# A change to a kernel

A Trainium2 kernel in Tile. Each change is traced through the code before it is run; then its result is given, and at the end why.

## The inputs

From the reference program:

~~~python
D_MODEL = 1024
BATCH = 1
SEQ = 512
DEPTH = 4
N_MIXERS = 3
CHUNK = 64
NORM_EPS = 1e-6
RET_HEADS = 4
RET_QK_DIM = D_MODEL // RET_HEADS
RET_V_DIM = 2 * D_MODEL // RET_HEADS
RET_IN = 2 * RET_HEADS * RET_QK_DIM + 2 * RET_HEADS * RET_V_DIM
ROPE_BASE = 10000.0
CONV_WIDTH = 31
GLA_HEADS = 4
GLA_K_DIM = D_MODEL // 2 // GLA_HEADS
GLA_V_DIM = D_MODEL // GLA_HEADS
GLA_IN = 2 * GLA_HEADS * GLA_K_DIM + 2 * GLA_HEADS * GLA_V_DIM
GLA_GATE_RANK = 16
GLA_GATE_NORMALIZER = 16.0
D_FF = 4 * D_MODEL
N_RET = (DEPTH + 2) // 3
N_CONV = (DEPTH + 1) // 3
N_GLA = DEPTH // 3
F32 = jnp.float32
kernel_name = "hybrid_retention_conformer_gla_encoder"
~~~

The reference program's inputs, by name, type and shape:

~~~text
x: float32 [1, 512, 1024]
positions: int32 [1, 512]
norm_gains: float32 [4, 4, 1024]
ret_w_in: float32 [2, 1024, 6144]
ret_decay_logit: float32 [2, 2, 4]
ret_w_out: float32 [2, 2048, 1024]
conv_w_in: float32 [1, 1024, 2048]
conv_b_in: float32 [1, 2048]
conv_w_dw: float32 [1, 31, 1024]
conv_b_dw: float32 [1, 1024]
conv_ln_gain: float32 [1, 1024]
conv_ln_bias: float32 [1, 1024]
conv_w_out: float32 [1, 1024, 1024]
conv_b_out: float32 [1, 1024]
gla_w_in: float32 [1, 1024, 3072]
gla_gate_w1: float32 [1, 2, 1024, 16]
gla_gate_w2: float32 [1, 2, 16, 512]
gla_gate_b: float32 [1, 2, 512]
gla_norm_gain: float32 [1, 256]
gla_w_out: float32 [1, 1024, 1024]
mlp_w_up: float32 [4, 1024, 4096]
mlp_w_down: float32 [4, 4096, 1024]
~~~

## The kernel

This version passes the check below. Parts that the changes do not touch are left out, as marked.

~~~python
from contextlib import ExitStack
import numpy as np
import concourse.bass as bass
import concourse.tile as tile
from concourse import mybir
from concourse._compat import with_exitstack
F32 = mybir.dt.float32
F32R = mybir.dt.float32r
I32 = mybir.dt.int32
U8 = mybir.dt.uint8
AF = mybir.ActivationFunctionType
ALU = mybir.AluOpType
# ... lines 13 to 16 left out
P = 128
T = 512
D = 1024
KD = D // P
DEPTH = 4
EPS = 1e-6
HEADS = 4
# ... lines 24 to 26 left out
HALVES = ((0, T // 2), (T // 2, T))
# ... lines 28 to 46 left out
def _pieces(n):
    from fractions import Fraction
    rest = Fraction(INV_2PI)
# ... lines 50 to 60 left out
class Panel:
    def __init__(self, hi, lo):
        self.hi, self.lo = hi, lo
        self.w = 8 * P // len(hi)
    def blk(self, i, w=P):
        t, a = divmod(i * w, self.w)
        return self.hi[t][:, a:a + w], self.lo[t][:, a:a + w]
class Stream:
    def __init__(self, K, src, ahead):
        self.K, self.src, self.ahead = K, src, ahead
        self.n = src.shape[0]
        self.ready, self.loaded, self.at = [], 0, 0
        self.aside = {}
    def ring(self):
        K = self.K
        return [[K.wp.tile([P, 8 * P], F32R, name=n, tag=n, bufs=K.wbufs)] for n in ("whi", "wlo")]
    def prep(self, parts=1):
        if self.loaded >= self.n:
            return []
        K = self.K
        nc = K.nc
        i = self.loaded
        self.loaded += 1
        raw = K.wp.tile([P, 8 * P], F32, name="wraw", tag="wraw", bufs=3)
        hi, lo = self.aside.pop(i, self.ring)()
        pan = Panel(hi, lo)
        self.ready.append(pan)
        def load(a, b):
            nc.sync.dma_start(raw[:, a:b], self.src[i][:, a:b])
        def split(a, b):
            for c in range(a, b, min(pan.w, b - a)):
                d = c + min(pan.w, b - a)
                t, o = divmod(c, pan.w)
                h, l = (x[t][:, o:o + d - c] for x in (hi, lo))
                nc.scalar.activation(h, raw[:, c:d], AF.Copy)
                nc.vector.tensor_tensor(l, raw[:, c:d], h.bitcast(F32), ALU.subtract)
        if parts == 1:
            load(0, 8 * P)
            split(0, 8 * P)
        else:
            w = 8 * P // parts
            return [(lambda a=a: load(a, a + w), lambda a=a: split(a, a + w)) for a in range(0, 8 * P, w)]
    def next(self, ahead=None):
        ahead = self.ahead if ahead is None else ahead
        while len(self.ready) < 1 + ahead and self.loaded < self.n:
            self.prep()
        self.at += 1
        return self.ready.pop(0)
    def keep(self, first, allocs):
        for i, fn in enumerate(allocs):
            self.aside[self.at + first + i] = fn
    def fill(self, n):
        while len(self.ready) < n and self.loaded < self.n:
            self.prep()
    def group(self, n, ahead=0):
        self.fill(n + ahead)
        self.at += n
        out, self.ready = self.ready[:n], self.ready[n:]
        return out
def _spare(pool, tag, bufs, w=8 * P):
    def alloc():
        return [[pool.tile([P, w], F32R, name=f"w{tag}", tag=tag, bufs=bufs) for _ in range(8 * P // w)] for _ in range(2)]
    return alloc
class Sums:
# ... lines 125 to 151 stand in the diff
        ps = K.st() if ps is None else ps
        K.nc.tensor.matmul(ps[:, a:b], lhsT=self.ones, rhs=self.acc[:, a:b], start=True, stop=True)
        return ps
class Close:
    def __init__(self, K, layer, which, nxt, late=False):
        self.K, self.layer, self.which, self.nxt, self.late = K, layer, which, nxt, late
        self.ys = [None] * KD
        self.sum = self.r = None
    def y(self, n):
        if self.ys[n] is None:
            self.ys[n] = self.K.hp.tile([P, T], F32, name="y", tag="y", bufs=KD)
        return self.ys[n]
    def first(self, n, ps):
        self.K.nc.scalar.activation(self.y(n), ps, AF.Copy)
    def add(self, n, ps, c=(0, T)):
        a, b = c
        y = self.ys[n][:, a:b]
        self.K.nc.vector.tensor_tensor(y, y, ps[:, a:b], ALU.add)
    def done(self, n, c=(0, T)):
        if self.sum is None:
            self.sum = Sums(self.K, self.K.ones[D])
        self.sum.add(self.ys[n][:, c[0]:c[1]], c)
    def half(self, c):
        K, nc = self.K, self.K.nc
        a, b = c
        if self.r is None:
            self.r = K.rp.tile([P, T], F32, name="ro", tag="ro", bufs=1)
            if self.nxt is not None:
                K.X = K.new_x()
        K.rsqrt(self.r, self.sum.mean(c), c)
        ts = {}
        with K.tc.manual_schedule(engines={DVE}):
            for k in range(KD + 2):
                if k < KD:
                    ts[k] = K.tmp()
                    nc.vector.scalar_tensor_tensor(ts[k][:, a:b], self.ys[k][:, a:b], K.gain(self.layer, self.which, k), self.r[:, a:b], ALU.mult, ALU.mult)
                if 1 <= k <= KD:
                    hk = K.h[k - 1][:, a:b]
                    nc.vector.tensor_tensor(hk, hk, ts[k - 1][:, a:b], ALU.add)
                    if self.nxt is None:
                        nc.sync.dma_start(K.out[(k - 1) * P:k * P, a:b], hk)
                    else:
                        K.split_hi(K.X[k - 1], hk, c, K.gain(*self.nxt, k - 1))
                if k >= 2 and self.nxt is not None:
                    K.split_lo(K.X[k - 2], K.h[k - 2][:, a:b], c, K.gain(*self.nxt, k - 2))
            if b == T and self.late:
                K.norm_sums()
class Kern:
# ... lines 200 to 206 left out
        self.wp = pool("wp")
        self.hp = pool("hp")
        self.tp = pool("tp")
        self.rp = pool("rp")
        self.pp = pool("pp", space=PSUM)
# ... lines 212 to 219 left out
        self.W = Stream(self, wst, 3)
# ... lines 221 to 230 left out
    def after(self, us, fn):
        self.later.append([us, fn])
    def tick(self, us):
        for e in self.later:
            e[0] -= us
        while self.later and self.later[0][0] <= 0:
            self.later.pop(0)[1]()
    def flush(self):
        while self.later:
            self.later.pop(0)[1]()
    def col(self, name, i=0):
        c = _COLS[name] + i
        return self.cst[:, c:c + 1]
    def gain(self, layer, which, i):
        return self.col("gain", (layer * 4 + which) * KD + i)
    def tmp(self):
        return self.tp.tile([P, T], F32, name="tmp", tag="tmp", bufs=4)
    def sq(self, w):
        t, a = self.sqs
        if a + w > T:
            t, a = self.tp.tile([P, T], F32, name="sq", tag="sq", bufs=2), 0
        self.sqs = t, a + w
        return t[:, a:a + w]
    def ps(self):
        return self.pp.tile([P, T], F32, name="ps", tag="ps", bufs=7)
    def st(self):
        return self.pp.tile([P, T], F32, name="st", tag="st", bufs=1)
    def pair(self, pool, tag, bufs, w=T):
        hi = pool.tile([P, w], F32R, name=f"{tag}h", tag=tag, bufs=bufs)
        lo = pool.tile([P, w], F32R, name=f"{tag}l", tag=tag, bufs=bufs)
        return hi, lo
    def split_hi(self, pr, src, c=(0, T), scale=None):
        hi = pr[0][:, c[0]:c[1]]
# ... lines 264 to 267 left out
    def split_lo(self, pr, src, c=(0, T), scale=None):
        hi, lo = pr[0][:, c[0]:c[1]].bitcast(F32), pr[1][:, c[0]:c[1]]
# ... lines 270 to 273 left out
    def split(self, pr, src, c=(0, T), scale=None):
        self.split_hi(pr, src, c, scale)
        self.split_lo(pr, src, c, scale)
    def mm3(self, out, A, B, start, stop):
        mm = self.nc.tensor.matmul
        mm(out, lhsT=A[0], rhs=B[0], start=start, stop=False)
        mm(out, lhsT=A[0], rhs=B[1], start=False, stop=False)
        mm(out, lhsT=A[1], rhs=B[0], start=False, stop=stop)
        self.tick(3 * (out.shape[-1] / 2400 + 0.0025))
# ... lines 283 to 296 left out
    def cut(self, X, c):
        return X[0][:, c[0]:c[1]], X[1][:, c[0]:c[1]]
    def new_x(self):
        return [self.pair(self.hp, "x", 2 * KD) for _ in range(KD)]
    def first_norm(self):
        nc = self.nc
        self.X = self.new_x()
        pieces = []
        with self.tc.manual_schedule(engines={ACT, DVE}):
            nc.scalar.preload_act_table_set("natural_log_exp_and_others")
            for k in range(KD):
                t = self.hp.tile([P, T], F32, name="h", tag="h", bufs=KD)
                self.h.append(t)
                if k % 2 == 0:
                    pieces += self.W.prep(2)
                nc.sync.dma_start(t, self.xT[k * P:(k + 1) * P, :])
                pieces[k][0]()
                self.split(self.X[k], t, scale=self.gain(0, 0, k))
                pieces[k][1]()
        g = DEPTH * 4 * KD
        nc.sync.dma_start(self.cst[:, g:], self.cst_src[:, g:])
    def norm_sums(self):
        self.hsum = Sums(self, self.ones[D])
        for a, b in HALVES:
            for k in range(KD):
                self.hsum.add(self.h[k][:, a:b], (a, b))
    def norm(self, us, then):
        if self.hsum is None:
            self.norm_sums()
        s, self.hsum = self.hsum, None
        self.r, self.waiting = None, []
        def finish():
            self.r = self.rp.tile([P, T], F32, name="rx", tag="rx", bufs=1)
            self.rsqrt(self.r, s.mean((0, T)))
            then()
        self.after(us, finish)
    def when(self, fn):
        if self.waiting is None:
            fn()
        else:
            self.waiting.append(fn)
    def release(self):
        fns, self.waiting = self.waiting, None
        for fn in fns:
            fn()
    def lead(self, n, evac, then=None, us=11.0):
        pan = self.W.group(n)
        pss = [self.ps() for _ in range(n)]
        for c in HALVES:
            for k in range(KD):
                for i in range(n):
                    self.mm3(pss[i][:, c[0]:c[1]], pan[i].blk(k), self.cut(self.X[k], c), k == 0, k == KD - 1)
            self.flush()
        self.W.fill(self.wbufs - n)
        def rest():
            for i in range(n):
                evac(i, pss[i], (0, T))
            self.release()
            if then is not None:
                self.after(2.5, then)
        self.norm(us, rest)
    def proj(self, X=None, ks=KD):
        X = self.X if X is None else X
        p = self.W.next()
        ps = self.ps()
        for k in range(ks):
# ... lines 363 to 369 stand in the diff
                K = len(group[0][1])
# ... lines 371 to 380 stand in the diff
        with self.tc.tile_pool(name="mlp", bufs=1) as mp:
            self.W.keep(FB * 2 * KD - 4, [_spare(mp, "w", 8)] * 4)
            for b in range(FB):
                act = [self.pair(mp, "act", 2 * KD) for _ in range(KD)]
                def up(n, ps, c):
                    lo, hi = c
                    t = self.tmp()
                    nc.vector.scalar_tensor_tensor(t[:, lo:hi], ps[:, lo:hi], 0.0, self.r[:, lo:hi], ALU.max, ALU.mult)
                    nc.scalar.activation(t[:, lo:hi], t[:, lo:hi], AF.Square)
                    self.split(act[n], t[:, lo:hi], c)
                n0 = 0
# ... lines 392 to 394 left out
                for n in range(n0, KD):
                    ps = self.proj()
                    self.when(lambda n=n, ps=ps: up(n, ps, (0, T)))
                def down(n, ps, c):
                    if b == 0:
                        close.first(n, ps)
                    else:
                        close.add(n, ps, c)
                n1 = KD - 4 if b == FB - 1 else KD
                for n in range(n1):
                    down(n, self.proj(act), (0, T))
                    if b == FB - 1:
                        close.done(n)
                if n1 < KD:
                    pan = self.W.group(4, 4)
                    self.trail([([pan[i].blk(k) for k in range(KD)], act, n1 + i) for i in range(4)], down, close)
    def angles(self, pool, tag, bufs, cos, sin):
# ... lines 412 to 417 left out
        nc.vector.tensor_scalar(ang, ang, self.col("inv_freq"), None, ALU.mult)
        ahi = new("ahi", F32R)
        alo = new("alo")
        nc.scalar.activation(ahi, ang, AF.Copy)
        nc.vector.tensor_tensor(alo, ang, ahi.bitcast(F32), ALU.subtract)
        acc, k, f = new("acc"), new("k"), new("f")
        def wrap(dst, src):
            nc.vector.tensor_scalar(k, src, MAGIC, None, ALU.add)
            nc.vector.tensor_scalar(k, k, MAGIC, None, ALU.subtract)
            nc.vector.tensor_tensor(dst, src, k, ALU.subtract)
# ... lines 428 to 430 left out
        for part, nbig, nall in ((ahi.bitcast(F32), 3, 5), (alo, 2, 4)):
            for i in range(nall):
                if i < nbig:
                    po.tensor_scalar(k, part, TURN[i], MAGIC, ALU.mult, ALU.add)
                    po.tensor_scalar(k, k, 1.0, -MAGIC, ALU.mult, ALU.add)
                    po.tensor_scalar(f, part, TURN[i], 0.0, ALU.mult, ALU.add)
# ... lines 437 to 454 left out
    def retention(self, layer, j, close):
        nc = self.nc
        with self.tc.tile_pool(name="ret", bufs=1) as rp:
# ... lines 458 to 470 left out
            rcol = rp.tile([P, HEADS], F32, name="rcol")
# ... lines 472 to 481 left out
            def values(h):
                pan = self.W.group(4)
                v = []
                pss = [self.ps() for _ in range(4)]
                start = layer == 0 and h == 0
                def rest():
                    for t in range(4):
                        v.append(self.pair(rp, "v", 8))
                        self.split(v[t], pss[t], scale=rcol[:, t:t + 1])
# ... lines 491 to 524 left out
            def gates():
                g = []
                for f in range(4):
                    ps = self.proj()
                    g.append(rp.tile([P, T], F32, name="o", tag="o", bufs=4))
                    nc.vector.tensor_tensor(g[f], ps, self.r, ALU.mult)
                    nc.scalar.activation(g[f], g[f], AF.Silu)
                return g
            def gated(o):
                og = []
                for f in range(4):
                    ps = self.proj()
                    t = self.tmp()
                    nc.vector.tensor_tensor(t, ps, self.r, ALU.mult)
                    nc.scalar.activation(t, t, AF.Silu)
                    nc.vector.tensor_tensor(o[f], o[f], t, ALU.mult)
                    og.append(self.pair(rp, "po", 8))
                    self.split(og[f], o[f])
                return og
# ... lines 544 to 552 left out
            def decay(h):
                if h == 0:
                    log_decays()
                E = rp.tile([P, EW], F32, name="E", tag="E", bufs=1)
# ... lines 557 to 560 left out
            def scores(q, k, E):
                ps4 = []
                for s in range(4):
                    ps = self.ps()
                    for i in range(2):
                        self.mm3(ps, self.cut(k[i], (s * P, (s + 1) * P)), q[i], i == 0, i == 1)
                    ps4.append(ps)
                pr = []
                for s in range(4):
                    t = self.tmp()
                    o = 384 - s * P
                    nc.vector.scalar_tensor_tensor(t, ps4[s], 1.0 / 16.0, E[:, o:o + T], ALU.mult, ALU.mult)
                    p = self.pair(rp, "po", 8)
                    self.split(p, t)
                    pr.append(p)
                return pr
            def attend(v, pr, g=None):
                pss = [self.ps() for _ in range(4)]
                for s in range(4):
                    for f in range(4):
                        self.mm3(pss[f], self.cut(v[s], (f * P, (f + 1) * P)), pr[s], s == 0, s == 3)
                s2 = Sums(self, self.ones[512])
                o = []
                for f in range(4):
                    s2.add(pss[f], (0, T))
                    if g is None:
                        o.append(rp.tile([P, T], F32, name="o", tag="o", bufs=4))
                        nc.scalar.activation(o[f], pss[f], AF.Copy)
                    else:
                        o.append(g[f])
                        nc.vector.tensor_tensor(o[f], pss[f], g[f], ALU.mult)
                og = []
                def finish():
                    ro = self.rp.tile([P, T], F32, name="ro", tag="ro", bufs=1)
                    self.rsqrt(ro, s2.mean((0, T)))
                    for f in range(4):
                        nc.vector.tensor_tensor(o[f], o[f], ro, ALU.mult)
                        if g is not None:
                            og.append(self.pair(rp, "po", 8))
                            self.split(og[f], o[f])
                self.after(3.0, finish)
                return o if g is None else og
            def project(h, og):
                for m in range(4):
                    p = self.W.next()
                    for i in range(2):
                        ps = self.ps()
                        for k in range(4):
                            self.mm3(ps, p.blk(4 * i + k), og[k], k == 0, k == 3)
                        if h == 0:
                            close.first(2 * m + i, ps)
                        else:
                            close.add(2 * m + i, ps)
            og = None
            self.W.keep(60, [_spare(rp, t, 8, T) for t in ("qk", "qk", "v", "v")])
            for h in range(HEADS):
                v = values(h)
                q, k = rotated()
                E = decay(h)
# ... lines 620 to 623 left out
                pr = scores(q, k, E)
                og = attend(v, pr, g) if h == 0 else gated(attend(v, pr))
            pan = self.W.group(4, 4)
            tiles = [([pan[n // 2].blk(4 * (n % 2) + k) for k in range(4)], og, n) for n in range(KD)]
            self.trail(tiles, close.add, close, self.side)
    def conv(self, layer, close):
        nc = self.nc
        with self.tc.tile_pool(name="conv", bufs=1) as op:
            self.W.keep(3 * KD - 4, [_spare(op, "w", 8)] * 4)
            with self.tc.tile_pool(name="taps", bufs=1) as cp:
# ... lines 634 to 639 left out
                def inp(n, ps, c):
                    i, gate = n // 2, n % 2 == 0
                    lo, hi = c
# ... lines 643 to 686 left out
                        o = co[i] if n == 0 else cp.tile([P, T], F32, name="pr", tag="pr", bufs=3)
# ... lines 688 to 717 left out
                def pair(i):
                    for n in (2 * i, 2 * i + 1):
                        ps = self.proj()
                        self.when(lambda n=n, ps=ps: inp(n, ps, (0, T)))
# ... lines 722 to 750 left out
            with self.tc.tile_pool(name="outp", bufs=1) as zp:
                Z = [self.pair(zp, "z", 2 * KD) for _ in range(KD)]
                rs = self.rp.tile([P, T], F32, name="ro", tag="ro", bufs=1)
                var = self.tmp()
                mu = msum.mean((0, T), self.ps())
                sq = vsum.mean((0, T))
                seed = self.tmp()
                with self.tc.manual_schedule(engines={ACT, DVE}):
# ... lines 759 to 767 left out
                    def finish(i, c):
# ... lines 769 to 772 left out
                    for c in HALVES:
                        first = c[0] == 0
# ... lines 775 to 778 left out
                        for i in range(KD + 1):
                            if i < KD:
# ... lines 781 to 783 left out
                                elif first:
                                    less_mean(i + 2 - KD, HALVES[1])
                            if i > 0:
                                self.split_lo(Z[i - 1], co[i - 1][:, c[0]:c[1]], c)
                            if first and i == 3:
                                self.rsqrt_newton(rs, var, seed, HALVES[1])
                def outp(n, ps, c):
                    lo, hi = c
                    nc.vector.tensor_scalar(close.y(n)[:, lo:hi], ps[:, lo:hi], self.col("conv_b_out", n), None, ALU.add)
                pan = self.W.group(4)
                pss = [self.ps() for _ in range(4)]
                for c in HALVES:
                    for k in range(KD):
                        for i in range(4):
                            self.mm3(pss[i][:, c[0]:c[1]], pan[i].blk(k), self.cut(Z[k], c), k == 0, k == KD - 1)
                for i in range(4):
                    outp(i, pss[i], (0, T))
                    close.done(i)
                pan = self.W.group(4, 4)
                self.trail([([pan[i].blk(k) for k in range(KD)], Z, 4 + i) for i in range(4)], outp, close)
    def gla(self, layer, close):
        nc = self.nc
        NB = T // P
        G16 = 1.0 / 16.0
        with self.tc.tile_pool(name="gla", bufs=1) as gp:
            reset = gp.tile([P, T], F32, name="reset")
            nc.gpsimd.memset(reset, 1.0)
            nc.gpsimd.memset(reset.rearrange("p (b t) -> p b t", t=P)[:, :, 0:1], 0.0)
            diff = gp.tile([P, P], I32, name="diff", tag="qd", bufs=2)
            nc.gpsimd.iota(diff, pattern=[[-1, P]], base=0, channel_multiplier=1)
            later = gp.tile([P, P], U8, name="later")
            nc.gpsimd.tensor_scalar(later, diff, 0, None, ALU.is_gt)
            rcol = gp.tile([P, NB], F32, name="rcol")
            def tokens():
                st = self.st()
                for t in range(NB):
                    nc.tensor.matmul(st[:, t:t + 1], lhsT=self.r[:, t * P:(t + 1) * P], rhs=self.onecol, start=True, stop=True)
                nc.vector.tensor_copy(rcol, st[:, :NB])
            u1 = self.pair(gp, "og", 8)
            q, k = [None] * HEADS, [None] * HEADS
            def plain(dst, ps, c, scale, tag, bufs):
                lo, hi = c
                if dst[0][dst[1]] is None:
                    dst[0][dst[1]] = gp.tile([P, T], F32, name=tag, tag=tag, bufs=bufs)
                t = dst[0][dst[1]]
                if scale is None:
                    nc.vector.tensor_tensor(t[:, lo:hi], ps[:, lo:hi], self.r[:, lo:hi], ALU.mult)
                else:
                    nc.vector.scalar_tensor_tensor(t[:, lo:hi], ps[:, lo:hi], scale, self.r[:, lo:hi], ALU.mult, ALU.mult)
                return t
            SC = float(P) ** -0.5
            def first(i, ps, c):
                if i == 0:
                    t = self.tmp()
                    nc.vector.tensor_tensor(t[:, c[0]:c[1]], ps[:, c[0]:c[1]], self.r[:, c[0]:c[1]], ALU.mult)
                    self.split(u1, t[:, c[0]:c[1]], c)
                elif i == 1:
                    plain((q, 0), ps, c, SC, "q", 1)
# ... lines 842 to 856 stand in the diff
            def log_gates(h):
                nc.scalar.preload_act_table_set("natural_log_exp_and_others")
                for d in range(2):
                    ln[d] = self.tmp()
                    nc.scalar.activation(ln[d], cum[h, d], AF.Abs)
                    nc.scalar.activation(ln[d], ln[d], AF.Exp, scale=-1.0)
                    nc.scalar.activation(ln[d], ln[d], AF.Ln, bias=1.0)
            tots = {}
            def sums(h):
                for d in range(2):
                    c, l = cum[h, d], ln[d]
                    nc.vector.scalar_tensor_tensor(l, c, 0.0, l, ALU.min, ALU.subtract)
                    nc.vector.tensor_tensor_scan(c, reset, l, 0.0, ALU.mult, ALU.add)
                    tots[h, d] = gp.tile([P, NB], F32, name="tot", tag="tot", bufs=4)
# ... lines 871 to 873 left out
            def decays(h):
                ops[h] = []
                for d in range(2):
                    c, tot = cum[h, d], tots[h, d]
                    qd = gp.tile([P, T], F32, name="qd", tag="qd", bufs=2)
                    kd = gp.tile([P, T], F32, name="kd", tag="kd", bufs=2)
                    ks = gp.tile([P, 3 * P], F32, name="ks", tag="ks", bufs=2)
                    qs = gp.tile([P, 6 * P], F32, name="qs", tag="qs", bufs=2)
                    D = gp.tile([P, NB + 1], F32, name="D", tag="D", bufs=2)
                    nc.vector.tensor_tensor(blocks(qd), blocks(c), c[:, P // 2 - 1::P].unsqueeze(2).to_broadcast([P, NB, P]), ALU.subtract)
                    far = ks if d == 0 else qs[:, :3 * P]
                    nc.vector.tensor_tensor(blocks(far), tot[:, :3].unsqueeze(2).to_broadcast([P, 3, P]), blocks(c[:, :3 * P]), ALU.subtract)
                    ops[h].append((qd, kd, qs, ks, D, tot, far))
            def exps(h):
                nc.scalar.preload_act_table_set("natural_log_exp_and_others")
                for d in range(2):
                    qd, kd, qs, ks, D, tot, far = ops[h][d]
                    sgn = 1.0 if d == 0 else -1.0
                    near = qs[:, :3 * P] if d == 0 else ks
                    nc.scalar.activation(D[:, :NB], tot, AF.Exp, scale=G16)
                    nc.scalar.activation(kd, qd, AF.Exp, scale=-sgn * G16)
                    nc.scalar.activation(qd, qd, AF.Exp, scale=sgn * G16)
                    nc.scalar.activation(far, far, AF.Exp, scale=G16)
                    nc.scalar.activation(near, cum[h, d][:, P:], AF.Exp, scale=G16)
            def operands(h):
                mul = lambda o, a, b: nc.vector.tensor_tensor(o, a, b, ALU.mult)
                for d in range(2):
                    qd, kd, qs, ks, D, _, _ = ops[h][d]
                    mul(qd, q[h], qd)
                    mul(kd, k[h], kd)
                    nc.vector.tensor_tensor(D[:, NB:], D[:, 1:2], D[:, 2:3], ALU.mult)
                    at = lambda t, i: t[:, i * P:(i + 1) * P]
                    def put(o, tgt, i, by=None):
                        if by is None:
# ... lines 908 to 910 left out
                    if d == 0:
                        mul(ks, k[h][:, :3 * P], ks)
                        put(5, 3, 2)
                        put(3, 2, 1)
                        put(4, 3, 2, 2)
                        put(0, 1, 0)
                        put(1, 2, 1, 1)
                        put(2, 3, 2, NB)
                    else:
                        mul(ks, k[h][:, P:], ks)
                        put(5, 0, 0)
                        put(3, 0, 0, 1)
                        put(4, 1, 1)
                        put(0, 0, 0, NB)
# ... lines 925 to 937 stand in the diff
                    mm(blk(ps, s), lhsT=blk(kdf, s), rhs=blk(qdf, s), start=True, stop=True)
                    if s < 3:
                        a, n = ((0, 3), (3, 2), (5, 1))[s]
                        mm(ps[:, (s + 1) * P:], lhsT=blk(ksf, s), rhs=qsf[:, a * P:(a + n) * P], start=True, stop=True)
# ... lines 942 to 994 stand in the diff
                    ps = self.proj()
                    g.append(gp.tile([P, T], F32, name="o", tag="o", bufs=2))
# ... lines 997 to 1013 stand in the diff
                    for i in range(4):
                        ps = self.ps()
                        for kk in range(2):
                            self.mm3(ps, p.blk(2 * i + kk), og[kk], kk == 0, kk == 1)
                        if h == 0:
                            close.first(4 * m + i, ps)
                        else:
                            close.add(4 * m + i, ps)
            def following(h):
# ... lines 1023 to 1062 stand in the diff
                tiles.append((b, ogs[-2] + ogs[-1], n))
            self.trail(tiles, close.add, close, self.side)
    def run(self):
# ... lines 1066 to 1071 stand in the diff
            kind, j = layer % 3, layer // 3
            close = Close(self, layer, 1, (layer, 2), True)
            if kind == 0:
                self.retention(layer, j, close)
            elif kind == 1:
                self.conv(layer, close)
            else:
                self.gla(layer, close)
            last = layer + 1 == DEPTH
            self.mlp(Close(self, layer, 3, None if last else (layer + 1, 0), not last and (layer + 1) % 3 == 0))
        self.flush()
@with_exitstack
def kernel_body(ctx: ExitStack, tc: tile.TileContext, xT: bass.AP, pos: bass.AP, cst: bass.AP, wst: bass.AP, out: bass.AP):
    Kern(ctx, tc, xT, pos, cst, wst, out).run()
def _feat(W, n):
    return W[:, n * P:(n + 1) * P].reshape(KD, P, P).transpose(1, 0, 2).reshape(P, 8 * P)
def _retention_panels(w_in, w_out):
    qk, vd = D, 2 * D
    def values(h):
        c = 2 * qk + h * T
        return [w_in[2 * i * P:2 * (i + 1) * P, c:c + T].reshape(2, P, T).transpose(1, 0, 2).reshape(P, 8 * P) for i in range(4)]
    def heads(h):
        return [_feat(w_in[:, o:o + qk], 2 * h + i) for o in (0, qk) for i in range(2)]
    def gates(h, fs):
        return [_feat(w_in[:, 2 * qk + vd:], 4 * h + f) for f in fs]
    def outs(h, ms):
        r = w_out[h * T:(h + 1) * T]
        return [r[:, 2 * m * P:2 * (m + 1) * P].reshape(4, P, 2, P).transpose(1, 2, 0, 3).reshape(P, 8 * P) for m in ms]
    out = []
    for h in range(HEADS):
        out += values(h) + heads(h)
        if h > 0:
            out += outs(h - 1, range(4))
        out += gates(h, range(4))
    return out + outs(HEADS - 1, range(4))
# ... lines 1107 to 1111 left out
def _gla_panels(w_in, w1, w2, w_out):
# ... lines 1113 to 1115 left out
    R = w1.shape[2]
    for d in range(2):
        w1p[:, 32 * d:32 * d + R] = w1[d]
        w2p[32 * d:32 * d + R, d] = w2[d]
    q = lambda h: _feat(w_in, h)
    k = lambda h: _feat(w_in[:, kd:], h)
    g = lambda i: _feat(w_in[:, 2 * kd + vd:], i)
    def values(h):
        c = 2 * kd + 2 * P * h
        return [w_in[4 * i * P:4 * (i + 1) * P, c:c + 2 * P].reshape(4, P, 2 * P).transpose(1, 0, 2).reshape(P, 8 * P) for i in range(2)]
    def outs(h):
        r = w_out[2 * P * h:2 * P * (h + 1)]
# ... lines 1128 to 1138 stand in the diff
    out = []
    for b in range(4):
        out += [_feat(w_up, KD * b + n) for n in range(KD)]
        out += [_feat(w_down[b * D:(b + 1) * D], n) for n in range(KD)]
    return out
def _per_feature(a):
    return a.reshape(-1, P).T
def kernel(**inputs):
    import concourse.bacc as bacc
    from concourse.bass_utils import run_bass_kernel_spmd
    a = {k: np.asarray(v) for k, v in inputs.items()}
    f32 = np.float32
    xT = np.ascontiguousarray(a["x"][0].T)
    pos = np.ascontiguousarray(np.broadcast_to(a["positions"][0], (P, T)))
    half = P
    inv = (np.float64(10000.0) ** (-np.arange(half, dtype=np.float64) / half)).astype(f32)
    parts = [
# ... lines 1156 to 1162 left out
        _per_feature(a["gla_gate_b"][0]),
        _per_feature(a["gla_norm_gain"][0]),
        np.broadcast_to(a["ret_decay_logit"].reshape(1, -1), (P, 2 * 2 * HEADS)),
# ... lines 1166 to 1170 left out
    for layer in range(DEPTH):
# ... lines 1172 to 1174 left out
        elif kind == 1:
# ... lines 1176 to 1182 left out
    for name, arr in (("xT", xT), ("pos", pos), ("cst", cst), ("wst", wst)):
        arrays[f"in_{name}_dram"] = arr
        args.append(nc.dram_tensor(f"in_{name}_dram", arr.shape, mybir.dt.from_np(arr.dtype), kind="ExternalInput").ap())
    args.append(nc.dram_tensor("out_0_dram", (D, T), F32, kind="ExternalOutput").ap())
# ... lines 1187 to 1190 left out
~~~

## The check

Each version is built for the chip and then run in the instruction-level simulator with its race detector on. The run must end, and the outputs must be finite and agree with the reference within bounds. A version can fail by a data race, a semaphore race, a deadlock, NaN or inf, wrong values, a read of memory that it has not written, or a refusal by the build. The simulator fills memory that was never written with NaN and refuses most reads of bytes that still belong to an earlier tile. Tile gives a tile its slot at its first write; tiles of one tag take their slots in the order in which the code first writes them, while other ready work may be reordered; a deadlock over slots is found when the kernel is built.

## Change 1, to the kernel above

~~~diff
--- before.py
+++ after.py
@@ -125,27 +125,22 @@
     def __init__(self, K, ones):
         self.K, self.ones = K, ones
         self.acc = K.rp.tile([P, T], F32, name="acc", tag="acc", bufs=2)
-        self.seen = {}
+        self.seen = []
     def add(self, src, c, square=True, scale=1.0):
         K = self.K
         nc = K.nc
         a, b = c
-        first = [h for h in HALVES if a <= h[0] and h[1] <= b and not self.seen.get(h)]
-        if square:
-            if first:
-                nc.scalar.activation(self.acc[:, a:b], src, AF.Square, scale=scale)
-            else:
-                t = K.sq(b - a)
-                nc.scalar.activation(t, src, AF.Square, scale=scale)
-                nc.vector.tensor_tensor(self.acc[:, a:b], self.acc[:, a:b], t, ALU.add)
+        first = not any(lo <= a and b <= hi for lo, hi in self.seen)
+        self.seen.append(c)
+        acc = self.acc[:, a:b]
+        if first:
+            nc.scalar.activation(acc, src, AF.Square if square else AF.Copy, scale=scale)
+        elif square:
+            t = K.sq(b - a)
+            nc.scalar.activation(t, src, AF.Square, scale=scale)
+            nc.vector.tensor_tensor(acc, acc, t, ALU.add)
         else:
-            if first:
-                nc.scalar.activation(self.acc[:, a:b], src, AF.Copy)
-            else:
-                nc.vector.tensor_tensor(self.acc[:, a:b], self.acc[:, a:b], src, ALU.add)
-        for h in HALVES:
-            if a <= h[0] and h[1] <= b:
-                self.seen[h] = True
+            nc.vector.tensor_tensor(acc, acc, src, ALU.add)
     def mean(self, c, ps=None):
         K = self.K
         a, b = c
@@ -363,7 +358,8 @@
             self.mm3(ps, p.blk(k), X[k], k == 0, k == ks - 1)
         return ps
     def trail(self, tiles, evac, close, side=1):
-        for c in HALVES:
+        pieces = HALVES if close.nxt is not None else self.ends
+        for c in pieces:
             n0 = side if c[0] == 0 else 1
             for group in [tiles[:n0]] + [[t] for t in tiles[n0:]]:
                 pss = [self.ps() for _ in group]
@@ -371,10 +367,12 @@
                 for k in range(K):
                     for ps, (blocks, X, _) in zip(pss, group):
                         self.mm3(ps[:, c[0]:c[1]], blocks[k], self.cut(X[k], c), k == 0, k == K - 1)
+                if len(group) > 1:
+                    self.W.fill(4)
                 for ps, (_, _, n) in zip(pss, group):
                     evac(n, ps, c)
                     close.done(n, c)
-            self.after(3.0 if c[0] == 0 else 5.0, lambda c=c: close.half(c))
+            self.after(5.0 if c[1] == T else 2.5, lambda c=c: close.half(c))
     def mlp(self, close):
         nc = self.nc
         FB = 4
@@ -842,15 +840,16 @@
                 elif i == 2:
                     plain((k, 0), ps, c, None, "k", 1)
             cum = {}
-            def logits():
-                p = self.W.next()
-                for h in range(HEADS):
-                    for d in range(2):
-                        ps = self.ps()
-                        self.mm3(ps, p.blk(d * HEADS + h), u1, True, True)
-                        c = gp.tile([P, T], F32, name="c", tag="c", bufs=8)
-                        nc.scalar.activation(c, ps, AF.Identity, bias=self.col("gla_gate_b", d * HEADS + h))
-                        cum[h, d] = c
+            def logits(p, h):
+                for d in range(2):
+                    ps = self.ps()
+                    self.mm3(ps, p.blk(d * HEADS + h), u1, True, True)
+                    c = cum[h, d] = gp.tile([P, T], F32, name="c", tag="c01" if h < 2 else "c23", bufs=4)
+                    b = self.col("gla_gate_b", d * HEADS + h)
+                    if h == 0:
+                        nc.scalar.activation(c, ps, AF.Identity, bias=b)
+                    else:
+                        nc.vector.tensor_scalar(c, ps, b, None, ALU.add)
             def blocks(t):
                 return t.rearrange("p (b t) -> p b t", t=P)
             ln, ops = {}, {}
@@ -925,13 +924,14 @@
                         put(1, 1, 1, 2)
                         put(2, 2, 2)
                     ops[h][d] = qd, kd, qs, ks
-            def scores(dec):
+            def scores(h):
                 mm = nc.tensor.matmul
-                (qdf, kdf, qsf, ksf), (qdb, kdb, qsb, ksb) = dec[0], dec[1]
+                (qdf, kdf, qsf, ksf), (qdb, kdb, qsb, ksb) = ops[h]
                 blk = lambda t, i: t[:, i * P:(i + 1) * P]
                 pd = self.ps()
                 for s in range(NB):
                     mm(blk(pd, s), lhsT=blk(kdb, s), rhs=blk(qdb, s), start=True, stop=True)
+                self.tick(0.9)
                 pr = []
                 for s in range(NB):
                     ps = self.ps()
@@ -942,53 +942,78 @@
                     if s > 0:
                         a, n = ((5, 1), (3, 2), (0, 3))[s - 1]
                         mm(ps[:, :s * P], lhsT=blk(ksb, s - 1), rhs=qsb[:, a * P:(a + n) * P], start=True, stop=True)
+                    self.tick(0.9)
                     t = self.tmp()
                     nc.scalar.activation(t, ps, AF.Copy)
                     nc.vector.copy_predicated(blk(t, s), later, blk(pd, s))
-                    p = self.pair(gp, "p", 4)
+                    p = self.pair(gp, "og", 8) if (h, s) == (0, 3) else self.pair(gp, "p" if s < 2 else "c23" if h + 1 == HEADS else "c01", 4)
                     self.split(p, t)
                     pr.append(p)
                 return pr
-            def values():
-                pan = self.W.group(2)
+            def values(h):
+                pan = self.W.group(2, 3)
                 pss = [self.ps() for _ in range(NB)]
+                v = []
+                def evac(t):
+                    if h != 1:
+                        v.append(self.pair(gp, "v", 8, 2 * P))
+                    elif t % 2 == 0:
+                        w = self.pair(gp, "og", 8)
+                        v.extend([self.cut(w, (0, 2 * P)), self.cut(w, (2 * P, T))])
+                    self.split(v[t], pss[t][:, :2 * P], (0, 2 * P), rcol[:, t:t + 1])
                 for half in ((0, 1), (2, 3)):
                     for kk in range(KD):
                         wb = pan[kk // 4].blk(kk % 4, 2 * P)
                         for t in half:
                             self.mm3(pss[t][:, :2 * P], self.cut(self.X[kk], (t * P, (t + 1) * P)), wb, kk == 0, kk == KD - 1)
-                self.flush()
-                v = []
-                for t in range(NB):
-                    v.append(self.pair(gp, "v", 8, 2 * P))
-                    self.split(v[t], pss[t][:, :2 * P], (0, 2 * P), rcol[:, t:t + 1])
+                    if h > 0:
+                        for t in half:
+                            evac(t)
+                if h == 0:
+                    self.flush()
+                    for t in range(NB):
+                        evac(t)
                 return v
-            def attend(v, pr, g=None):
+            def attend(h, v, pr, g):
                 pss = [self.ps() for _ in range(2)]
                 for s in range(NB):
                     for f in range(2):
                         self.mm3(pss[f], self.cut(v[s], (f * P, (f + 1) * P)), pr[s], s == 0, s == NB - 1)
                 s2 = Sums(self, self.ones[D])
-                o = []
+                o, og = [], []
                 for f in range(2):
                     s2.add(pss[f], (0, T), scale=2.0)
-                    if g is None:
-                        o.append(gp.tile([P, T], F32, name="o", tag="o", bufs=2))
+                    o.append(g[f] if h == 0 else gp.tile([P, T], F32, name="o", tag="o", bufs=2))
+                    if f < len(g):
+                        nc.vector.tensor_tensor(o[f], pss[f], g[f], ALU.mult)
+                    else:
                         nc.scalar.activation(o[f], pss[f], AF.Copy)
-                    else:
-                        o.append(g[f])
-                        nc.vector.tensor_tensor(o[f], pss[f], g[f], ALU.mult)
-                og = []
+                ro = self.rp.tile([P, T], F32, name="ro", tag="ro", bufs=1)
+                def normed(f):
+                    nc.vector.scalar_tensor_tensor(o[f], o[f], self.col("gla_norm_gain", f), ro, ALU.mult, ALU.mult)
+                def split(f):
+                    og.append(self.pair(gp, "og", 8))
+                    self.split(og[f], o[f])
                 def finish():
-                    ro = self.rp.tile([P, T], F32, name="ro", tag="ro", bufs=1)
                     self.rsqrt(ro, s2.mean((0, T)))
-                    for f in range(2):
-                        nc.vector.scalar_tensor_tensor(o[f], o[f], self.col("gla_norm_gain", f), ro, ALU.mult, ALU.mult)
-                        if g is not None:
-                            og.append(self.pair(gp, "og", 8))
-                            self.split(og[f], o[f])
-                self.after(5.0, finish)
-                return o if g is None else og
+                    if not g or h == 0:
+                        for f in range(2):
+                            normed(f)
+                            if h == 0:
+                                split(f)
+                self.after(self.fin[h], finish)
+                def rest():
+                    for f in range(len(g), 2):
+                        nc.vector.tensor_tensor(o[f], o[f], gate(), ALU.mult)
+                        if not g:
+                            split(f)
+                    if h > 0 and g:
+                        self.flush()
+                        for f in range(2):
+                            normed(f)
+                            split(f)
+                    return og
+                return rest
             def gates():
                 g = []
                 for f in range(2):
@@ -997,17 +1022,12 @@
                     nc.vector.tensor_tensor(g[f], ps, self.r, ALU.mult)
                     nc.scalar.activation(g[f], g[f], AF.Silu)
                 return g
-            def gated(o):
-                og = []
-                for f in range(2):
-                    ps = self.proj()
-                    t = self.tmp()
-                    nc.vector.tensor_tensor(t, ps, self.r, ALU.mult)
-                    nc.scalar.activation(t, t, AF.Silu)
-                    nc.vector.tensor_tensor(o[f], o[f], t, ALU.mult)
-                    og.append(self.pair(gp, "og", 8))
-                    self.split(og[f], o[f])
-                return og
+            def gate():
+                ps = self.proj()
+                t = self.tmp()
+                nc.vector.tensor_tensor(t, ps, self.r, ALU.mult)
+                nc.scalar.activation(t, t, AF.Silu)
+                return t
             def project(h, og):
                 for m in range(2):
                     p = self.W.next()
@@ -1023,40 +1043,48 @@
                 plain((q, h + 1), self.proj(), (0, T), SC, "q", 1)
                 plain((k, h + 1), self.proj(), (0, T), None, "k", 1)
             ogs = []
-            self.W.keep(30, [_spare(gp, "c", 8, T), _spare(gp, "c", 8, T)])
+            self.W.keep(30, [_spare(gp, "c01", 4, T)])
+            self.W.keep(33, [_spare(gp, "c23", 4, T)])
             with self.tc.manual_schedule(engines={ACT}):
                 self.lead(3, first, tokens, 7.0)
-                v = values()
-                logits()
+                v = values(0)
+                p = self.W.next()
+                logits(p, 0)
                 log_gates(0)
+                for h in range(1, HEADS):
+                    logits(p, h)
                 sums(0)
                 decays(0)
                 exps(0)
                 operands(0)
                 g = gates()
+                following(0)
                 for h in range(HEADS):
-                    more = h + 1 < HEADS
-                    if more:
+                    last = h + 1 == HEADS
+                    if not last:
                         log_gates(h + 1)
                         sums(h + 1)
-                    if h > 0:
-                        v = values()
-                    if 0 < h < HEADS - 1:
-                        project(h - 1, ogs[h - 1])
-                    if h == 0:
-                        following(h)
-                    pr = scores(ops[h])
-                    if more:
+                    if h > 1:
+                        v = values(h)
+                    pr = scores(h)
+                    if not last:
                         decays(h + 1)
                         exps(h + 1)
-                    o = attend(v, pr, g if h == 0 else None)
                     if h == 0:
-                        self.after(5.2, lambda h=h: operands(h + 1))
-                    elif more:
+                        v1 = values(1)
+                    elif not last:
                         following(h)
+                    if not last:
                         operands(h + 1)
-                    ogs.append(o if h == 0 else gated(o))
-            pan = self.W.group(4, 4)
+                    if h > 0:
+                        g = [gate()] if last else []
+                    rest = attend(h, v, pr, g)
+                    if h == 0:
+                        v = v1
+                    elif not last:
+                        project(h - 1, ogs[h - 1])
+                    ogs.append(rest())
+            pan = self.W.group(4)
             tiles = []
             for n in range(KD):
                 b = [pan[2 * i + n // 4].blk(2 * (n % 4) + kk) for i in range(2) for kk in range(2)]
@@ -1066,6 +1094,8 @@
         self.taps = [(0, 10)] * 2 + [(10, 10)] * 2 + [(12, 10)] * 2 + [(16, 5), (31, 0)]
         self.shift_at = 60.0
         self.side = 6
+        self.fin = 2.0, 8.0, 8.0, 2.0
+        self.ends = HALVES
         self.norm_at, self.tok_at = 22.0, 4.5
         self.first_norm()
         for layer in range(DEPTH):
@@ -1128,11 +1158,12 @@
         return [r[:, 4 * m * P:4 * (m + 1) * P].reshape(2, P, 4, P).transpose(1, 2, 0, 3).reshape(P, 8 * P) for m in range(2)]
     out = [_feat(w1p, 0), q(0), k(0)] + values(0) + [w2p.reshape(P, 8 * P)]
     gates = lambda h: [g(2 * h), g(2 * h + 1)]
-    out += gates(0) + [q(1), k(1)]
+    out += gates(0) + [q(1), k(1)] + values(1)
     for h in range(1, HEADS):
-        out += values(h)
+        if h > 1:
+            out += values(h)
         if h < HEADS - 1:
-            out += outs(h - 1) + [q(h + 1), k(h + 1)]
+            out += [q(h + 1), k(h + 1)] + outs(h - 1)
         out += gates(h)
     return out + outs(HEADS - 2) + outs(HEADS - 1)
 def _mlp_panels(w_up, w_down):
~~~

### Trace

1. Hunks in order.
- `Sums`: `seen` becomes a list of ranges; the first-write test changes. Touches `acc`.
- `trail`: pieces come from `HALVES` or `self.ends`, `self.W.fill(4)` follows a multi-tile group, and the delays change.
- `logits(p, h)`: one head per call; tag "c" (8) becomes "c01" and "c23" (4 each); heads 1 to 3 are evacuated on VectorE.
- `scores(h)`: extra ticks; `pr` pairs in "og", "p", "c01" or "c23".
- `values(h)`: `group(2, 3)`; head 1 stores into "og".
- `attend` returns `rest`; `gate()` replaces `gated`.
- The head loop, the `keep` indices, `group(4)`, `fin`, `ends`, and the host's panel order change.

2. Does `Sums.add` still overwrite exactly once? `done(n)` uses (0,512). A later (0,256) finds lo=0<=0 and 256<=512, so it accumulates. In `norm_sums` the first half starts at k=0 and accumulates for k=1..7; the second half likewise. A full range after two halves would overwrite, but no printed caller does that: `trail` stays in halves, `mlp` and `conv` go from full to halves. The `msum`/`vsum` adds are left out. Non-square first writes are a Copy with scale 1.0, as before.

3. Do the panels match? Host: 0 w1p, 1 q0, 2 k0, 3-4 v0, 5 w2p, 6-7 g0, 8-9 q1 k1, 10-11 v1, 12-13 q2 k2, 14-15 outs0, 16-17 g1, 18-19 v2, 20-21 q3 k3, 22-23 outs1, 24-25 g2, 26-27 v3, 28-29 g3, 30-31 outs2, 32-33 outs3. Kernel: `lead(3` takes 0-2, `values(0)` 3-4, `next()` 5, `gates()` 6-7, `following(0)` 8-9. h=0: `values(1)` 10-11. h=1: `following(1)` 12-13, `project(0` 14-15, two `gate()` 16-17. h=2: 18-19, 20-21, 22-23, 24-25. h=3: `values(3)` 26-27, `[gate()]` 28, the `gate()` in `rest` 29. `group(4)` 30-33. They agree, 34 in all.

4. Can a spare panel seize c01 or c23 too early? Panel 30 has c01, 33 has c23. After the `gate()` of panel 25, `next` has loaded up to 28. `values(3)` fills five: 26..30, so panel 30 follows `attend(2)`, the last c01 reader, and head 3 uses c23 only. The gate at 28 loads 31, the one at 29 loads 32. Panel 33 is loaded only by `group(4)`, after `attend(3)` has read the c23 pairs. No inversion.

5. c01 by hand, 4 slots. `logits` fills c[0,0], c[0,1], c[1,0], c[1,1]. `scores(0)` s=2 needs two; `exps(0)` was the last reader of cum[0]. For s=3 the others still hold cum[1], and the code goes to "og" there. `scores(1)` s=2 and s=3 take cum[1] (dead after `exps(1)` in trip 0) and pr(0,2), read by `attend(0)`. Head 2 reuses head 1's. c23 holds cum[2], cum[3]; both are dead after `exps(3)` in trip 2, before `scores(3)`.

6. "og" by hand, 8 slots: u1 (2), pr(0,3) (2), two pairs of head 1 values (4): full. og(0) is written in `finish`; it needs u1, last read by `logits`, and pr(0,3), read by `attend(0)`, both emitted earlier. og(1) takes the values' slots after `attend(1)`. og(2) takes og(0)'s after `project(0`; og(3) takes og(1)'s after `project(1`. og(2) and og(3) remain for the trail.

7. Is og(0) filled before `project(0, ogs[0])`? `fin[0]` is 2.0; `rest` returns the same list object. `scores(1)` ticks 0.9 five times, so `finish` runs at the third tick. In trip 1, `finish` (8.0) must run before `split(f)` in `rest`. `project(0` issues 16 `mm3` at about 0.647, 10.4 in all, so `normed` is emitted inside it, before any gate multiply. Trip 2 is alike. Head 3: g has one entry, `finish` does only `rsqrt`, and `rest` flushes before `normed` and `split`. The scale `ro` therefore exists on every path.

8. Does `following(0)` before the loop clobber q or k (one buffer each)? q[0] and k[0] are read in `operands(0)`, emitted earlier. `following(1)` comes after `operands(1)` (trip 0), `following(2)` after `operands(2)` (trip 1). Each later `operands(h + 1)` finds its q and k.

9. "o" has 2 slots: g for head 0, then o(1), o(2), o(3). o(0) is last read by `split` in `finish`, run in `scores(1)` ahead of `attend(1)`; the later ones are read in `rest`. The tmp tag (4): `ln` is consumed by `sums(h)`, and the held `g[0]` in trip 3 is one tile. "tot" has 4: `sums(2)` follows `exps(0)`. "p" holds two pairs, read by the preceding `attend`. "v" serves heads 0, 2 and 3, each after the last reader.

10. Could the fixed ScalarE order close a loop? In `values(2)` the split of panel 22 may wait for a ring slot freed by panel 18's matmuls (the value of `wbufs` is left out). Those need panels 18 and 19, already split, and four PSUM tiles of 7 whose evacuations were emitted before. `evac` follows on ScalarE, but the second half uses its own two tiles, so nothing waits backwards. `values(1)` is the same, after `scores(0)`.

11. `trail`'s `fill(4)` loads 34..37 while 31 and 32 are in the ring. The earlier version put 32 and 33 there with 34..37, emitted earlier still; the demand stays six. In retention four are already ready, so the call does nothing; `mlp` and `conv` have groups of one. This code lies outside the ScalarE manual block.

12. Operands: `tensor_scalar(c, ps, b, None, ALU.add)` has one PSUM tensor input and a [P,1] scalar on VectorE, which the Trainium skill's PSUM page allows. Head 1's values are `self.cut` views of 256 columns of a 512 tile, and `evac` splits over (0,256), so both halves are written before `attend(1)`. rcol is written by `tokens`, forced by `flush()` in `values(0)`. Space: c01 plus c23 equal the old "c"; nothing grows. `self.ends` is set before the layers run.

13. Weighing: no fault found. The riskiest new access is panel 33's write into c23 while `scores(3)` still needs it; closed by `pan = self.W.group(4)` after the loop, since `next` reaches only 32. Unseen lines (`wbufs`, the conv sums) leave a remainder; a slot deadlock would be the likeliest failure. The forecast is that it passes.

Verdict before the run: it passes the check (chance of passing: 86 in 100).

### Result

The version passed the check.

## Why change 1 passed

A near version deadlocked:

~~~text
DeadlockException: Deadlock detected!
Tile wraw_12165 (needed by I-12168, InstDMACopy from kernel.py::89) is waiting for a slot of tag 'wraw' (without tag= or offset=, a tile's tag is its name) of pool 'wp' (bufs=3); all of that tag's slots are held by wraw_11865, wraw_11871, wraw_12132.
Tile ph_11826 (needed by I-11828, InstActivation from kernel.py::260) is waiting for a slot of tag 'p' of pool 'gla' (bufs=4); all of that tag's slots are held by ph_11804, ph_11815, pl_11805, pl_11816.
[cut]
~~~

From that version to this one (the hunks that bear on the fault; 8 others are left out):

~~~diff
--- before.py
+++ after.py
@@ -940,13 +943,14 @@
                         a, n = ((5, 1), (3, 2), (0, 3))[s - 1]
                         mm(ps[:, :s * P], lhsT=blk(ksb, s - 1), rhs=qsb[:, a * P:(a + n) * P], start=True, stop=True)
+                    self.tick(0.9)
                     t = self.tmp()
                     nc.scalar.activation(t, ps, AF.Copy)
                     nc.vector.copy_predicated(blk(t, s), later, blk(pd, s))
-                    p = self.pair(gp, "c01" if h and s > 1 else "p", 4)
+                    p = self.pair(gp, "og", 8) if (h, s) == (0, 3) else self.pair(gp, "p" if s < 2 else "c23" if h + 1 == HEADS else "c01", 4)
                     self.split(p, t)
                     pr.append(p)
                 return pr
             def values(h):
-                pan = self.W.group(2, 2 if h + 1 == HEADS else 3)
+                pan = self.W.group(2, 3)
                 pss = [self.ps() for _ in range(NB)]
                 v = []
~~~

The tightest place is head 0's four score pairs, which must all coexist with "p" (4 slots, two pairs). The passing line is `p = self.pair(gp, "og", 8) if (h, s) == (0, 3) else self.pair(gp, "p" if s < 2 else "c23" if h + 1 == HEADS else "c01", 4)`. It sends head 0's s = 2 to "c01", where `exps(0)` has finished with cum[0], and s = 3 to "og".

The near version had `"c01" if h and s > 1 else "p"`, so head 0 asked "p" for eight tiles. The message shows ph_11826 waiting while two pairs hold the slots. The names step by 11 twice (11804, 11815, 11826). The s = 3 pass has one matmul fewer, so the waiting pair is s = 2.

The old kernel also put four pairs in "p", but there `attend` followed without `values()` between, so its s = 0 matmuls could free the first pair. Now `v1 = values(1)` lies between, and its ScalarE splits queue behind the blocked one under `manual_schedule(engines={ACT})`. Until they run, `pd`, the s = 3 scores and the four tiles of `values(1)` hold six of the 7 "ps" slots, one too many for the two tiles of `attend`. The stalled `wraw` write is a later panel's load (`InstDMACopy`); two of the slots it needs are held by wraw_11865 and wraw_11871, likely the panels that `values(1)` loads, whose splits wait in the same queue. The rule, a pair needing slots whose release depends on work behind it, comes from the code and the message.

On a chip. No chip run of this version is shown, and a pass in the simulator leaves that open.

The trace in hindsight. The forecast was right. Steps 5, 6 and 9 decided it: "c01" gives cum[0]'s two slots to s = 2, "og" totals 2 + 2 + 4 = 8, and "p" carries two pairs. Recounted: 34 panels, 16 × 0.6475 = 10.36, the third 0.9 tick passing 2.0, and panels 26 to 30 in `values(3)`; all agree. Step 13 ranked panel 33's "c23" write as riskiest, whereas the near run shows the "p" choice in `scores` was the live danger; step 9 had closed that only briefly. Steps 2 and 10 rested on left-out lines (`msum`/`vsum`, `wbufs`); the pass settles those doubts for the simulator and the build only.

To carry over. When new work is moved between writing a set of tiles and their first reader, on an engine with a fixed order, count the tiles alive together per tag for every head, the first included, and check that no release needs work queued behind the waiting write.
